# A change to a kernel

A Trainium2 kernel in raw Bass. Each change is traced through the code before it is run; then its result is given, and at the end why.

## The inputs

From the reference program:

~~~python
D_MODEL = 1024
BATCH = 1
SEQ = 256
DEPTH = 2
CTX_LEN = 256
GRID_W = 64
MLA_HEADS = 8
MLA_NOPE = 64
MLA_ROPE = 32
MLA_V = 64
MLA_QK = MLA_NOPE + MLA_ROPE
Q_LORA = 768
KV_LORA = 256
NA_HEADS = 8
NA_DIM = 64
NA_KH = 8
NA_KW = 16
D_FF = 4 * D_MODEL
N_BRANCH = 2
ROPE_BASE = 10000.0
ROPE_PAIRS = MLA_ROPE // 4
EPS = 1e-6
Q_BLOCK = 128
OFF_CQ = N_BRANCH * D_MODEL
OFF_CKV = OFF_CQ + Q_LORA
OFF_KR = OFF_CKV + KV_LORA
OFF_NA = OFF_KR + MLA_ROPE
IN_COLS = OFF_NA + 3 * NA_HEADS * NA_DIM
N_MEM = 256
GROUP_WIDTH = 512
D_MIX = 4 * GROUP_WIDTH
NORM_EPS = 1e-6
RET_HEADS = 4
RET_HEAD_DIM = 128
RET_CHUNK = 128
SSD_HEADS = 8
SSD_HEAD_DIM = 64
SSD_GROUPS = 2
SSD_STATE = 128
SSD_CONV = 4
SSD_CHUNK = 128
SSD_BC = SSD_GROUPS * SSD_STATE
SSD_CONV_DIM = GROUP_WIDTH + 2 * SSD_BC
SSD_NORM_GROUP = GROUP_WIDTH // SSD_GROUPS
DT_MIN = 1e-3
DT_MAX = 1e-1
A_INIT_MIN = 1.0
A_INIT_MAX = 16.0
SB_HEADS = 4
SB_HEAD_DIM = 128
SB_BLOCK = 128
MEM_HEADS = 4
MEM_HEAD_DIM = 128
def setup_inputs(seed=0):
    out = dict(first_inputs(seed))
    for name, value in second_inputs(seed + 1).items():
        if name != "x":
            out[name + "_2"] = value
    return out
def setup_inputs(seed=0):
    import zlib
    import numpy as np
    out = dict(_drawn_inputs(seed))
    spreads = {}
    factors = {'g_qa': 8.0,
     'g_mla_q': 8.0,
     'g_mla_k': 8.0,
     'g_na_q': 8.0,
     'g_na_k': 8.0,
     'rpb': 8.0,
     'pre_norm_g_2': 2.781,
     'post_norm_g_2': 4.782,
     'conv_b_2': 4.294,
     'd_skip_2': 200.0,
     'ssd_norm_g_2': 18.338,
     'mem_norm_g_2': 8.0}
    for name, (base, spread) in spreads.items():
        noise = np.random.default_rng([zlib.crc32(name.encode()), seed]).standard_normal(out[name].shape)
        drawn = base * np.exp(spread * noise) if base else spread * noise
        out[name] = jnp.asarray(drawn.astype(out[name].dtype))
    for name, factor in factors.items():
        out[name] = (out[name] * factor).astype(out[name].dtype)
    return out
~~~

## The kernel

This version passes the check below. Parts that the changes do not touch are left out, as marked.

~~~python
from contextlib import ExitStack
import numpy as np
import concourse.bass as bass
from concourse import mybir
F32 = mybir.dt.float32
ALU = mybir.AluOpType
ACT = mybir.ActivationFunctionType
AXX = mybir.AxisListType.X
P = 128
D, L, T, TC = 1024, 2, 256, 256
KT = D // P
TT = T + TC
QL, KVL, NH, NOPE, ROPE, VD = 768, 256, 8, 64, 32, 64
QK = NOPE + ROPE
ND = 64
FF = 4 * D
# ... lines 17 to 20 left out
GRID, KW, KH = 64, 16, 8
# ... lines 22 to 24 left out
GT = 8
NG = FF // P // GT
# ... lines 27 to 32 left out
def weight_entries():
    out = []
    def add(key, src, l, k0, nk, cols):
        out.append((key, src, l, k0, nk, cols))
    for l in range(L):
        for j in range(ADA if l == 0 else 0):
            add(("ada", l, j), "w_ada", l, 0, KT, range(256 * j, 256 * j + 256))
        for i in range(6):
            add(("cq", l, i), "w_in", l, 0, KT, range(C_CQ + P * i, C_CQ + P * i + P))
        for i in range(2):
            add(("ckv", l, i), "w_in", l, 0, KT, range(C_CKV + P * i, C_CKV + P * i + P))
        add(("kr", l), "w_in", l, 0, KT, range(C_KR, C_KR + ROPE))
# ... lines 45 to 52 stand in the diff
        for h in range(NH):
            add(("uq", l, h), "w_uq", l, 0, 6, range(QK * h, QK * h + QK))
        for j in range(ADA if l + 1 < L else 0):
            add(("ada", l + 1, j), "w_ada", l + 1, 0, KT, range(256 * j, 256 * j + 256))
        for n in range(KT):
            cols = range(P * n, P * n + P)
# ... lines 59 to 64 left out
        for g in range(NG):
# ... lines 66 to 69 left out
    for l in range(L):
# ... lines 71 to 75 left out
        for which, c0, n in (("xbc", O_XBC, 8), ("rq", O_RQ, 4), ("rk", O_RK, 4), ("sq", O_SQ, 4),
# ... lines 77 to 127 left out
def program(nc, dram, numbers):
    chunks, place = weight_chunks()
    ctx = ExitStack()
    with ctx:
# ... lines 132 to 139 left out
        def signal(name, *key, by=1):
            s = sem(name)
            count[name] += by
            assert (name, *key) not in seen, (name, *key)
            seen[(name, *key)] = count[name]
            return s, by
        def event(name, *key):
            assert not numbers or (name, *key) in numbers, (name, *key)
            return sem(name), numbers.get((name, *key), 1)
# ... lines 149 to 160 left out
        def given(ring_name, key):
            return rings[ring_name][numbers.get(("slot", ring_name, key), 0)]
        def bank(key):
            return given("bank", key)
        buffers("bank", [ctx.enter_context(nc.psum_tensor(f"bank{i}", [P, 512], F32)) for i in range(BANKS)])
# ... lines 166 to 173 left out
        sq_all = sb("sq", [P, 4, TT])
# ... lines 175 to 197 left out
        krope = prob_all
# ... lines 199 to 206 left out
        ident, ones, pair, eps, one = c("ident"), c("ones"), c("pair"), c("eps"), c("one")
        cq = lowrank[:, 0:3072].rearrange("p (k t) -> p k t", k=6)
        ckv = lowrank[:, 3072:4096].rearrange("p (k t) -> p k t", k=2)
# ... lines 210 to 212 left out
        mk = wide[:, 4096:8192].rearrange("p (h t) -> p h t", h=NH)
# ... lines 214 to 221 left out
        mem = wide[:, 0:2048].rearrange("p (k t) -> p k t", k=KT)
# ... lines 223 to 268 left out
        def _(pe):
            used = {"chunk": -1, "open": set()}
            def next_bank(*key, until):
                return take(pe, "bank", key, until)
            def weights(*key):
                i, off, nk, w = place[key]
                if i != used["chunk"]:
                    used["chunk"] = i
                    pe.wait_ge(*event(f"weights_in{slots[i][1]}", i))
                used["open"].add(i)
                return ring[:, slots[i][1], off:off + nk * w].rearrange("p (k w) -> p k w", k=nk)
# ... lines 280 to 295 left out
            def full(ins, *key):
                ins.then_inc(*signal("psum_full", *key))
                for i in used["open"]:
                    seen[("chunk_used", i)] = key
                used["open"] = set()
            def linear(out, w, src, ready=None, first=True, last=True):
                nk = w.shape[1]
                for k in range(nk):
                    if ready:
                        pe.wait_ge(*event(*ready, k))
                    mm = pe.matmul(out, w[:, k, :], src(k), start=first and k == 0, stop=last and k == nk - 1)
# ... lines 307 to 317 stand in the diff
                    return sum_squares((name, i), l, 1, w, pair)
# ... lines 319 to 330 stand in the diff
                mm = pe.matmul(ps[NOPE:QK, 0:T], c("rot")[NOPE:QK, :], src, start=True, stop=True)
                full(mm, *key)
            def value_tile(name, l, lw, src, i, t):
                w = weights(name, lw, i)
                ps = next_bank(name, l, i, t, until=("v_copied", name, l, i, t))
                for k in range(KT):
                    mm = pe.matmul(ps[:, 0:256], src(k)[:, P * t:P * t + P], w[:, k, :], start=k == 0, stop=k == KT - 1)
                full(mm, name, l, i, t)
            def values(name, l, lw, src):
                for i in range(2):
                    for t in range(2):
                        value_tile(name, l, lw, src, i, t)
            def softmax_attention(g, n, nk, score, value, until="y_copied", between=None):
                for u in range(n + 2):
                    if u < n:
                        ps = next_bank(g, "S", u, until=("exp", g, u))
                        full(score(ps, u), g, "S", u)
                        if between:
                            between(u)
                    if u >= 2:
                        pe.wait_ge(*event("probs", g, u - 2))
                        ps = next_bank(g, "T", u - 2, until=("probT", g, u - 2))
                        for k in range(nk):
                            mm = pe.transpose(ps[:, P * k:P * k + P], given("prob", (g, u - 2))[:, P * k:P * k + P], ident)
                        full(mm, g, "T", u - 2)
# ... lines 356 to 358 left out
            def one_value(g, hd, value, until):
                pe.wait_ge(*event("probT", g, 2 * hd + 1))
                ps = next_bank(g, "Y", hd, until=(until, g, hd))
                full(value(ps, hd), g, "Y", hd)
            def modulation(l, j):
                if j < ADA:
                    w = weights("ada", l, j)
                    ps = next_bank("ada", l, j, until=("ada_copied", l, j))
# ... lines 367 to 369 left out
                    full(mm, "ada", l, j)
                if j:
                    ps = next_bank("adaT", l, j - 1, until=("mod", l, j - 1))
                    row = given("tmp", ("ada", l, j - 1))
# ... lines 374 to 376 left out
                    full(mm, "adaT", l, j - 1)
            pe.wait_ge(*event("con_in"))
            for l in range(L):
                t0 = q0(l)
                cw = TT - t0
# ... lines 382 to 385 left out
                sum_squares("n1", l, KT, TT)
                for name, n, c0 in (("cq", 6, t0), ("ckv", 2, 0)):
                    for i in range(n):
                        ps = next_bank(name, l, i, until=("copied", name, l, i))
                        mm = linear(ps[:, 0:TT - c0], weights(name, l, i), lambda k: h[:, k, c0:TT], ("h", "n1", l))
                        full(mm, name, l, i)
                ps = next_bank("kr", l, 0, until=("copied", "kr", l, 0))
                full(linear(ps[NOPE:QK, :], weights("kr", l), lambda k: h[:, k, :]), "kr", l, 0)
                sum_squares("cq", l, 6, cw)
                sum_squares("ckv", l, 2, TT)
                for name, c0 in (("nq", t0), ("nk", 0)):
                    for i in range(5):
                        if i < 4:
                            ps = next_bank(name, l, i, until=("copied", name, l, i))
                            full(linear(ps[:, 0:TT - c0], weights(name, l, i), lambda k: h[:, k, c0:TT]), name, l, i)
                        if i:
                            head_sum(name, i - 1, l, TT - c0)
# ... lines 403 to 412 stand in the diff
                        value_tile("nv", l, l, lambda k: h[:, k, :], i // 4, i % 4)
                for i in range(NH + 2):
                    if i < NH:
                        ps = next_bank("mq", l, i, until=("copied", "mq", l, i))
                        mm = linear(ps[0:QK, 0:cw], weights("uq", l, i), lambda k: cq[:, k, t0:TT], ("normed", "cq", l))
                        full(mm, "mq", l, i)
                    if i < 4:
                        w = weights("uv", l)
                        ps = next_bank("mv", l, 0, i, until=("v_copied", "mv", l, 0, i))
                        for k in range(2):
                            mm = pe.matmul(ps[:, :], ckv[:, k, P * i:P * i + P], w[:, k, :], start=k == 0, stop=k == 1)
                        full(mm, "mv", l, 0, i)
                    if 0 < i <= NH:
                        head_sum("mq", i - 1, l, cw)
                    if i > 1:
                        pe.wait_ge(*event("normed", ("mq", i - 2), l, 0))
                        rotate(("qrot", l, i - 2), mq[NOPE:QK, i - 2, TC:TT], ("q_sin", l, i - 2))
                for gi, (gname, qs, ks, vs, rows, qcol, nk, _) in enumerate(groups(l)):
                    def score(ps, u):
                        a, r = rows(u // 2)
# ... lines 433 to 436 left out
                        else:
                            pe.wait_ge(*event("normed", ("nk", 3), l, 0))
# ... lines 439 to 450 left out
                    softmax_attention((gname, l), 2 * NH, nk, score, value, between=next_modulation)
                for g in groups(l):
                    pe.wait_ge(*event("y_copied", (g[0], l), NH - 1))
# ... lines 454 to 477 left out
            for lw in range(L):
# ... lines 479 to 529 left out
                for hd in range(8):
# ... lines 531 to 540 left out
                    full(mm, "ssdY", l, hd // 2) if hd % 2 else mm.then_inc(*signal("ssd_half", l, hd))
# ... lines 542 to 605 left out
                for n in range(KT):
                    ps = next_bank("out2", l, n, until=("out_copied", l, n))
                    full(linear(ps[:, 0:T], weights("out2", lw, n), y2), "out2", l, n)
                sum_squares("n4", l, KT, T)
        @block.sync
        def _(sp):
# ... lines 612 to 615 left out
            for i, (_, size) in enumerate(chunks):
                split, slot, before, _, _ = slots[i]
                if before is not None and slots[before][0]:
                    sp.wait_ge(*event("w_lo", before))
                elif before is not None:
                    sp.wait_ge(*event("psum_full", *chunk_used(before)))
# ... lines 622 to 627 left out
            sp.wait_ge(*event("x_out", 2 * L - 1, KT - 1))
# ... lines 629 to 631 left out
        def _(pool):
            for l in range(L):
                pool.wait_ge(*event("psum_full", "mq", l, NH - 1))
                pool.dma_start(bias[:, :, :, :], dram["bias"][l]).then_inc(*signal("bias_in", l, by=16))
            pool.wait_ge(*event("psum_full", "out", L - 1, KT - 1))
            pool.dma_start(con2, dram["con2"]).then_inc(*signal("con2_in", by=16))
            pool.wait_ge(*event("psum_full", "ff2", L - 1, NG - 1, KT - 1))
            pool.dma_start(mem, dram["mem"]).then_inc(*signal("mem_in", by=16))
        @block.scalar
        def _(act):
            def rms(name, l, n, rows, w, used):
                r = take(act, "rs", (name, l), used)[0:rows, 0:w]
                act.wait_ge(*event("psum_full", "ss", name, l))
# ... lines 645 to 653 stand in the diff
                act.activation(dst, bank(src_key)[:, 0:dst.shape[-1]], ACT.Copy).then_inc(*signal("v_copied", name, l, i, t))
            def modulation(l, j):
                if j < ADA:
                    row = take(act, "tmp", ("ada", l, j), ("psum_full", "adaT", l, j))
                    act.wait_ge(*event("psum_full", "ada", l, j))
                    act.activation(row[0:2, 0:256], bank(("ada", l, j))[0:2, 0:256], ACT.Copy).then_inc(*signal("ada_copied", l, j))
            def softmax(g, n, w, between=None):
                for u in range(n + 2):
                    if u < n:
                        e = take(act, "prob", (g, u), ("psum_full", g, "T", u))
                        act.wait_ge(*event("neg_max", g, u))
                        act.activation(e[:, 0:w], bank((g, "S", u))[:, 0:w], ACT.Exp, bias=stat[:, u % 4, 0:1],
# ... lines 666 to 668 left out
                    if u >= 2:
# ... lines 670 to 673 left out
                        act.activation(probT[:, (v // 2) % 2, 0:w // P, P * (v % 2):P * (v % 2) + P],
                                           bank((g, "T", v))[:, 0:w].rearrange("p (k q) -> p k q", q=P), ACT.Copy).then_inc(*signal("probT", g, v))
            split_next = {"at": 0}
            def split_weights(key, l):
                for i in range(split_next["at"], place[key][0] + 2):
                    split, slot, _, pair, before = slots[i]
# ... lines 680 to 684 left out
                    if before is not None:
                        act.wait_ge(*event("psum_full", *chunk_used(before)))
# ... lines 687 to 692 left out
                    act.activation(w_parts[pair][:, 0, 0:size], ring[:, slot, 0:size], ACT.Copy).then_inc(*signal("w_hi", i))
            act.preload_act_table_set("natural_log_exp_and_others")
            act.wait_ge(*event("par_in"))
            act.activation(silc[:, 0, :], p("c"), ACT.Exp, scale=-1.0).then_inc(*signal("c_exp"))
            act.wait_ge(*event("con_in"))
            act.wait_ge(*event("x_in"))
            for l in range(L):
# ... lines 700 to 706 stand in the diff
                    rms(name, l, D, P, TT - c0, ("scaled", name, l, KT - 1))
                    if name == "n2":
                        for k in range(KT):
                            act.wait_ge(*event("scaled", name, l, k))
                            if k == 0:
                                act.wait_ge(*event("psum_full", "g2", l, KT - 1))
                            r = given("raw", ("n2", l, k))
                            for s in ((1, 0) if c0 == 0 else (0,)):
                                cols = slice((1 - s) * TC, (1 - s) * TC + TC)
# ... lines 716 to 719 left out
                    for k in range(KT):
                        act.wait_ge(*event("scaled", name, l, k))
                        for s in ((1, 0) if c0 == 0 else (0,)):
                            cols = slice((1 - s) * TC, (1 - s) * TC + TC)
                            ins = act.activation(h[:, k, cols], h[:, k, cols], ACT.Identity,
# ... lines 725 to 730 stand in the diff
                for name, n, c0 in (("cq", 6, t0), ("ckv", 2, 0)):
                    for i in range(n):
                        act.wait_ge(*event("copied", name, l, i))
                        square(name, l, i, n, heads1[name][:, i, c0:TT])
                act.wait_ge(*event("copied", "kr", l, 0))
                act.activation(krope[NOPE:QK, 1, :], krope[NOPE:QK, 0, :], ACT.Square).then_inc(*signal("kr_squared", l))
                rms("cq", l, QL, P, cw, ("normed", "cq", l, 5))
                rms("ckv", l, KVL, P, TT, ("normed", "ckv", l, 1))
                for name, c0 in (("nq", t0), ("nk", 0)):
                    for i in range(5):
                        if i < 4:
                            act.wait_ge(*event("copied", name, l, i))
                            square((name, i), l, 0, 1, heads1[name][:, i, c0:TT])
                        if i:
                            rms((name, i - 1), l, ND, P, TT - c0, ("normed", (name, i - 1), l, 0))
# ... lines 746 to 752 stand in the diff
                        j, t = divmod(i, 4)
                        copy_values("nv", l, j, t, nv[:, t, 256 * j:256 * j + 256], ("nv", l, j, t))
                for i in range(NH + 1):
                    if i < NH:
                        act.wait_ge(*event("copied", "mq", l, i))
                        square(("mq", i), l, 0, 1, mq[0:QK, i, t0:TT], slice(0, QK))
                    if i < 4:
                        copy_values("mv", l, 0, i, mv[:, i, :], ("mv", l, 0, i))
                    if i:
                        rms(("mq", i - 1), l, QK, QK, cw, ("normed", ("mq", i - 1), l, 0))
                for gi, (gname, _, _, _, _, _, nk, _) in enumerate(groups(l)):
                    if gname == "na":
                        act.wait_ge(*event("psum_full", ("mla" if l else "mlac", l), "Y", NH - 1))
                        act.wait_ge(*event("psum_full", "nv", l, 1, 3))
                        for k in range(KT):
                            act.activation(h_parts[:, 0, k, t0:TT], h[:, k, t0:TT], ACT.Copy).then_inc(*signal("h_hi", "h", l, k))
# ... lines 769 to 771 left out
                    softmax((gname, l), 2 * NH, P * nk, next_modulation)
                split_weights(("g1", l, 0), l)
                last = ("na" if l else "nac", l)
                for k in range(KT):
                    act.wait_ge(*event("y_copied", last, NH - 1))
                    act.activation(b_parts[:, 0, k, t0:TT], yT[:, k, t0:TT], ACT.Copy).then_inc(*signal("b_hi", "y", l, k))
                for n in range(KT):
                    split_weights(("g1", l, n), l)
                    for name, other in (("g1", "mo"), ("g2", "no")):
# ... lines 781 to 783 left out
                        act.activation(e[:, 0:cw], bank((name, l, n))[:, 0:cw], ACT.Exp, scale=-1.0).then_inc(*signal("gate_exp", name, l, n))
                for k in range(KT):
                    act.wait_ge(*event("yg", l, k))
                    act.wait_ge(*event("psum_full", "no", l, KT - 1))
                    act.activation(b_parts[:, 0, k, t0:TT], yg[:, k, t0:TT], ACT.Copy).then_inc(*signal("b_hi", "yg", l, k))
# ... lines 789 to 793 left out
                for g in range(NG):
                    for n in range(GT * g, GT * g + GT):
# ... lines 796 to 800 left out
                        act.activation(b_parts[:, 0, n % GT, t0:TT], r, ACT.Copy).then_inc(*signal("b_hi", "ff", l, g, n % GT))
                    for n in range(KT):
                        split_weights(("ff2", l, g, n), l)
            def norm3(l):
                for k in range(KT):
                    if l > L:
                        act.wait_ge(*event("x_out", l - 1, k))
                    else:
                        act.wait_ge(*event("x_mlp", L - 1, NG - 1, k))
# ... lines 810 to 816 left out
            for lw in range(L):
                l = L + lw
                for i in range(4):
                    act.wait_ge(*event("psum_full", "memk", l, i))
                    act.activation(heads2["memk"][:, i, :], bank(("memk", l, i))[:, 0:T], ACT.Copy).then_inc(*signal("copied2", "memk", l, i))
# ... lines 822 to 844 left out
                def gate_exp(n):
# ... lines 846 to 848 left out
                    act.activation(e[:, 0:T], bank(("gate", l, i))[:, 0:T], ACT.Exp, scale=-1.0).then_inc(*signal("gate_exp2", l, i))
                for t in range(2):
                    copy_values("xs", l, 0, t, vals2["xs"][:, t, :], ("xsT", l, t))
                for hd in range(8):
# ... lines 853 to 855 left out
                    act.activation(e[:, 0:W2], bank(("seg", l, hd))[:, 0:W2], ACT.Exp).then_inc(*signal("seg_exp", l, hd))
                    gate_exp(hd)
                for g in range(2):
                    for k in range(2):
                        act.wait_ge(*event("ssd_gated", l, 2 * g + k))
                        square(("ssd", g), l, k, 2, y2(4 + 2 * g + k))
# ... lines 862 to 864 left out
                for hd in range(4):
                    act.wait_ge(*event("ret_centre", l, hd))
                    square(("ret", hd), l, 0, 1, y2(hd))
                for hd in range(4):
                    rms(("ret", hd), l, P, P, T, ("gated", l, hd))
                for hd in range(6):
                    if hd < 4:
                        s = take(act, "sq", ("sb", l, hd), ("psum_full", "sbT", l, hd))
                        s2 = given("sb_abs", (l, hd))
# ... lines 874 to 878 left out
                    if hd > 1:
                        z = given("work", ("sb_logit", l, hd - 2))[:, 0:W2]
# ... lines 881 to 883 left out
                for k in range(KT):
                    act.wait_ge(*event("out_copied", l, k))
                    square("n4", l, k, KT, yo[:, k, :])
                rms("n4", l, D, P, T, ("x_out", l, KT - 1))
        @block.vector
        def _(dve):
            steps = [0]
            def then(ins):
                steps[0] += 1
                ins.then_inc(*signal("vector_step", steps[0]))
                dve.wait_ge(*event("vector_step", steps[0]))
# ... lines 895 to 900 stand in the diff
            def sigmoid(e):
                then(dve.tensor_scalar(e, e, 1.0, None, ALU.add))
                then(dve.reciprocal(e, e))
            def softmax(g, n, w, biased, y_out, between=None):
                for u in range(n + 5):
                    if u < n:
                        s = bank((g, "S", u))
# ... lines 908 to 912 left out
                    if 1 <= u <= n:
# ... lines 914 to 916 left out
                        e = given("prob", (g, v))[:, 0:w]
# ... lines 918 to 933 left out
            def low_part(parts, k, src, cols, name, *key):
                dve.wait_ge(*event(f"{name}_hi", *key, k))
                dve.tensor_tensor(parts[:, 1, k, cols], src, parts[:, 0, k, cols].bitcast(F32),
# ... lines 937 to 942 left out
            for i, (name, n) in enumerate((("g_mla_q", QK), ("g_na_q", ND))):
                then(dve.tensor_scalar(gq[:, 2 * i:2 * i + 2], p(name), float(n) ** -0.5, None, ALU.mult))
            def modulation(l, j):
# ... lines 946 to 948 left out
                a = bank(("adaT", l, j))[:, 0:4].rearrange("p (n s) -> p n s", s=2)
                dve.wait_ge(*event("psum_full", "adaT", l, j))
                for s in (1, 0):
                    ins = dve.tensor_tensor(mod(l, s)[:, 2 * j:2 * j + 2], a[:, :, s], p("b_ada", l)[:, 2 * j:2 * j + 2],
                                            ALU.add)
                ins.then_inc(*signal("mod", l, j))
            for l in range(L):
                t0 = q0(l)
                cw = TT - t0
                def norm(name, c0, which):
                    dve.wait_ge(*event("rs", name, l))
                    r = given("rs", (name, l))
                    for k in range(KT):
                        for s in ((1, 0) if c0 == 0 else (0,)):
                            cols = slice((1 - s) * TC, (1 - s) * TC + TC)
                            ins = dve.scalar_tensor_tensor(h[:, k, cols], x[:, k, cols], amp[:, which, k, s:s + 1],
# ... lines 965 to 970 stand in the diff
                for which, g in ((0, "g_attn"), (1, "g_mlp")):
                    for s in range(2):
                        at = 8 + 24 * which
                        then(dve.scalar_tensor_tensor(amp[:, which, :, s], mod(l, s)[:, at:at + 8], 1.0, p(g, l),
                                                      ALU.add, ALU.mult))
                norm("n1", 0, 0)
# ... lines 977 to 982 stand in the diff
                dve.tensor_scalar(krope[NOPE:QK, 2, :], krope[NOPE:QK, 0, :], p("g_mla_k", l)[NOPE:QK, :], None,
                                      ALU.mult).then_inc(*signal("kr_gain", l))
                for name, n, c0, g in (("cq", 6, t0, "g_qa"), ("ckv", 2, 0, "g_kva")):
                    for i in range(n):
                        scale_norm(name, l, i, heads1[name][:, i, c0:TT], p(g, l)[:, i:i + 1], slice(0, P), TT - c0, (name, l))
                for name, c0 in (("nq", t0), ("nk", 0)):
                    gain = gq[:, 2 + l:3 + l] if name == "nq" else p("g_na_k", l)
                    for i in range(5):
                        if i < 4:
                            copy(name, l, i, heads1[name][:, i, c0:TT])
                        if i:
                            dve.wait_ge(*event("squared", (name, i - 1), l, 0))
                            scale_norm((name, i - 1), l, 0, heads1[name][:, i - 1, c0:TT], gain, slice(0, P), TT - c0,
                                       ((name, i - 1), l))
                kr = krope[NOPE:QK, 2, TC:TT]
                e = krope[NOPE:QK, 0, 0:T]
                dve.wait_ge(*event("psum_full", "krot", l))
                dve.wait_ge(*event("kr_squared", l))
                dve.tensor_tensor(e, bank(("krot", l))[NOPE:QK, 0:T], c("sin")[NOPE:QK, :], ALU.mult).then_inc(*signal("krot_sin", l))
                then(dve.tensor_tensor(kr, kr, c("cos")[NOPE:QK, :], ALU.mult))
                dve.wait_ge(*event("krot_sin", l))
# ... lines 1004 to 1010 stand in the diff
                        r = given("rs", (("mk", v), l))
                        dve.scalar_tensor_tensor(mk[0:NOPE, v, :], mk[0:NOPE, v, :], p("g_mla_k", l)[0:NOPE, :],
                                                 r[0:NOPE, :], ALU.mult, ALU.mult)
                        dve.tensor_tensor(mk[NOPE:QK, v, :], krope[NOPE:QK, 2, :], r[NOPE:QK, :], ALU.mult).then_inc(*signal("k_ready", l, v))
                for i in range(NH + 2):
                    if i < NH:
                        copy("mq", l, i, mq[0:QK, i, t0:TT], slice(0, QK))
                    if 0 < i <= NH:
                        v = i - 1
                        scale_norm(("mq", v), l, 0, mq[0:QK, v, t0:TT], gq[0:QK, l:l + 1], slice(0, QK), cw, (("mq", v), l))
                    if i > 1:
                        v = i - 2
                        e = krope[NOPE:QK, 0, T * (v % 2):T * (v % 2) + T]
                        q = mq[NOPE:QK, v, TC:TT]
                        dve.wait_ge(*event("psum_full", "qrot", l, v))
                        dve.tensor_tensor(e, bank(("qrot", l, v))[NOPE:QK, 0:T], c("sin")[NOPE:QK, :], ALU.mult).then_inc(*signal("q_sin", l, v))
                        then(dve.tensor_tensor(q, q, c("cos")[NOPE:QK, :], ALU.mult))
                        dve.wait_ge(*event("q_sin", l, v))
                        dve.tensor_tensor(q, q, e, ALU.add).then_inc(*signal("roped", "mq", l, v))
                for gi, (gname, _, _, _, _, qcol, nk, y0) in enumerate(groups(l)):
                    def y_out(hd):
                        r = slice(VD * (hd % 2), VD * (hd % 2) + VD)
                        dve.wait_ge(*event("psum_full", (gname, l), "Y", hd))
                        dve.tensor_copy(yT[r, y0 + hd // 2, qcol:qcol + T], bank(((gname, l), "Y", hd))[r, 0:T]).then_inc(*signal("y_copied", (gname, l), hd))
                    if gname == "na":
                        for k in range(KT):
                            low_part(h_parts, k, h[:, k, t0:TT], slice(t0, TT), "h", "h", l)
# ... lines 1038 to 1041 left out
                    softmax((gname, l), 2 * NH, P * nk, gname == "na", y_out, next_modulation)
                split_weights(("g1", l, 0))
                for k in range(KT):
                    dve.wait_ge(*event("b_hi", "y", l, k))
                    ins = dve.tensor_tensor(b_parts[:, 1, k, t0:TT], yT[:, k, t0:TT],
                                            b_parts[:, 0, k, t0:TT].bitcast(F32), ALU.subtract)
                    ins.then_inc(*(signal("b_lo", "y", l, k) if k < 4 else signal("b_lo", "y4", l, k - 4)))
                for n in range(KT):
                    es = []
                    for name, other in (("g1", "mo"), ("g2", "no")):
                        split_weights((name, l, n))
                        e = given("tmp", (name, l, n))[:, 0:cw]
# ... lines 1054 to 1056 left out
                        dve.tensor_tensor(e, e, bank((other, l, n))[:, 0:cw], ALU.mult).then_inc(*signal("merged", other, l, n))
# ... lines 1058 to 1060 left out
                for k in range(KT):
                    low_part(b_parts, k, yg[:, k, t0:TT], slice(t0, TT), "b", "yg", l)
                def residual(n, base, done, *key):
                    dve.wait_ge(*event("psum_full", *key))
                    for s in ((1, 0) if t0 == 0 else (0,)):
                        cols = slice((1 - s) * TC, (1 - s) * TC + TC)
                        ins = dve.scalar_tensor_tensor(
                            x[:, n, cols], bank(key)[:, cols.start - t0:cols.stop - t0],
                            mod(l, s)[:, base + n:base + n + 1], x[:, n, cols], ALU.mult, ALU.add)
                    ins.then_inc(*signal(done, *key[1:]))
# ... lines 1071 to 1076 stand in the diff
                        r = take(dve, "raw", ("n2", l, k), ("h_lo", "n2", l, k))
                        for s in ((1, 0) if t0 == 0 else (0,)):
                            cols = slice((1 - s) * TC, (1 - s) * TC + TC)
                            ins = dve.scalar_tensor_tensor(
                                r[:, cols], x[:, k, cols], amp[:, 1, k, s:s + 1],
                                given("rs", ("n2", l))[:, cols.start - t0:cols.stop - t0], ALU.mult, ALU.mult)
                        ins.then_inc(*signal("scaled", "n2", l, k))
                    if k:
                        v = k - 1
                        r = given("raw", ("n2", l, v))
                        dve.wait_ge(*event("h_hi", "n2", l, v))
                        for s in ((1, 0) if t0 == 0 else (0,)):
                            cols = slice((1 - s) * TC, (1 - s) * TC + TC)
                            ins = dve.scalar_tensor_tensor(h_parts[:, 1, v, cols], r[:, cols], mod(l, s)[:, 24 + v:25 + v],
                                                           h_parts[:, 0, v, cols].bitcast(F32), ALU.add, ALU.subtract)
                        ins.then_inc(*signal("h_lo", "n2", l, v))
                for g in range(NG):
                    for n in range(GT * g, GT * g + GT + 1):
                        if n < GT * g + GT:
                            split_weights(("ff1", l, n))
                            r = take(dve, "raw", ("ff", l, n), ("b_lo", "ff", l, g, n % GT))[:, t0:TT]
                            dve.wait_ge(*event("psum_full", "ff1", l, n))
                            dve.tensor_scalar(r, bank(("ff1", l, n))[:, 0:cw], 0.0, None, ALU.max).then_inc(*signal("relu", l, n))
                        if n > GT * g:
                            v = (n - 1) % GT
                            low_part(b_parts, v, given("raw", ("ff", l, n - 1))[:, t0:TT], slice(t0, TT), "b", "ff", l, g)
# ... lines 1103 to 1108 stand in the diff
                    dve.scalar_tensor_tensor(h2[:, k, :], x2[:, k, :], p("pre", l - L)[:, k:k + 1],
                                             given("rs", ("n3", l))[:, 0:T], ALU.mult, ALU.mult).then_inc(*signal("h2", l, k))
            def memory_gain(l):
                for k in range(KT):
# ... lines 1113 to 1118 stand in the diff
                                  ALU.mult).then_inc(*signal("mem_normed", k))
            dve.wait_ge(*event("con2_in"))
            dve.wait_ge(*event("mem_normed", KT - 1))
            memory_gain(L)
            for lw in range(L):
                l = L + lw
# ... lines 1125 to 1127 left out
                for t in range(2):
                    dve.tensor_tensor(delta[:, 0, 8 * t:8 * t + 8], bank(("dt", l))[:, 8 * t:8 * t + 8],
# ... lines 1130 to 1132 left out
                def conv_silu(i):
                    e = given("tmp", ("conv", l, i))[:, 0:T]
# ... lines 1135 to 1137 left out
                for i in range(9):
                    if i < 8:
                        dve.wait_ge(*event("psum_full", "xbc", l, i))
                        dve.tensor_copy(conv_in[:, i, :], bank(("xbc", l, i))[:, 0:T]).then_inc(*signal("copied", "xbc", l, i))
                        dve.wait_ge(*event("copied", "xbc", l, i))
# ... lines 1143 to 1145 left out
                        for j in range(1, 4):
                            ins = dve.scalar_tensor_tensor(xbc[:, i, j:T], conv_in[:, i, 0:T - j], taps[:, 3 - j:4 - j],
# ... lines 1148 to 1151 left out
                for name in ("rq", "rk"):
                    for i in range(4):
                        ps = bank((name, l, i))
# ... lines 1155 to 1166 left out
                def gate_silu(n):
# ... lines 1168 to 1171 left out
                    dve.tensor_tensor(gate[:, i, :], e, bank(("gate", l, i))[:, 0:T], ALU.mult).then_inc(*signal("gated_in", "gate", l, i))
                for g in range(2):
                    dve.wait_ge(*event("psum_full", "cb", l, g))
                    dve.tensor_tensor(cbm[:, g, :], bank(("cb", l, g))[:, 0:W2], c2("causal"), ALU.mult).then_inc(*signal("cb_masked", l, g))
# ... lines 1176 to 1182 left out
                def ssd_y(j):
                    dve.wait_ge(*event("psum_full", "ssdY", l, j))
                    dve.scalar_tensor_tensor(y2(4 + j), xbc[:, j, :], p("d_skip", lw)[:, j:j + 1],
                                                 bank(("ssdY", l, j))[:, 0:T], ALU.mult, ALU.add).then_inc(*signal("ssd_skip", l, j))
# ... lines 1187 to 1205 left out
                for g in range(2):
                    dve.wait_ge(*event("rs", ("ssd", g), l))
                    for k in range(2):
                        j = 2 * g + k
                        dve.scalar_tensor_tensor(y2(4 + j), y2(4 + j), p("ssd", lw)[:, j:j + 1],
                                                     given("rs", (("ssd", g), l))[:, 0:T], ALU.mult, ALU.mult).then_inc(*signal("gated", l, 4 + j))
                for hd in range(5):
# ... lines 1213 to 1218 left out
                    if hd:
                        dve.wait_ge(*event("psum_full", "retY", l, hd - 1))
                        dve.tensor_copy(y2(hd - 1), bank(("retY", l, hd - 1))[:, 0:T]).then_inc(*signal("ret_y", l, hd - 1))
# ... lines 1222 to 1225 left out
                for hd in range(4):
                    dve.wait_ge(*event("rs", ("ret", hd), l))
                    dve.wait_ge(*event("squared", ("ret", hd), l, 0))
                    then(dve.tensor_tensor(y2(hd), y2(hd), given("rs", (("ret", hd), l))[:, 0:T], ALU.mult))
                    dve.tensor_tensor(y2(hd), y2(hd), gate[:, hd, :], ALU.mult).then_inc(*signal("gated", l, hd))
                for hd in range(7):
                    if hd < 4:
                        z = take(dve, "work", ("sb_logit", l, hd), ("psum_full", "sbY", l, hd))[:, 0:W2]
                        dve.wait_ge(*event("psum_full", "sbS", l, hd))
                        dve.tensor_scalar(z, bank(("sbS", l, hd))[:, 0:W2], float(P) ** -0.5, None,
# ... lines 1236 to 1239 left out
                    if 0 < hd < 5:
                        v = hd - 1
                        z = given("work", ("sb_logit", l, v))[:, 0:W2]
                        s = given("sq", ("sb", l, v))[:, 0:W2]
# ... lines 1244 to 1247 left out
                    if 1 < hd < 6:
                        v = hd - 2
                        z = given("work", ("sb_logit", l, v))[:, 0:W2]
                        dve.wait_ge(*event("psum_full", "sbT", l, v))
                        then(dve.scalar_tensor_tensor(z, bank(("sbT", l, v))[:, 0:W2], -1.0, z, ALU.mult, ALU.add))
                        dve.tensor_tensor(z, z, c2("neg"), ALU.add).then_inc(*signal("sb_tail", l, v))
                    if hd > 2:
                        v = hd - 3
                        dve.wait_ge(*event("psum_full", "sbY", l, v))
                        dve.tensor_tensor(y2(8 + v), bank(("sbY", l, v))[:, 0:T], gate[:, 8 + v, :],
                                          ALU.mult).then_inc(*signal("gated", l, 8 + v))
                def y_out(hd):
                    dve.wait_ge(*event("psum_full", ("memory", l), "Y", hd))
                    dve.tensor_tensor(y2(12 + hd), bank((("memory", l), "Y", hd))[:, 0:T], gate[:, 12 + hd, :],
                                          ALU.mult).then_inc(*signal("mem_gated", ("memory", l), hd))
                softmax(("memory", l), 8, T, False, y_out)
# ... lines 1264 to 1269 stand in the diff
                for k in range(KT):
# ... lines 1271 to 1276 stand in the diff
        v = np.asarray(v, np.float32)
        return v.reshape(-1, P).T
    def pad(v):
        out = np.zeros((P, v.shape[0]), np.float32)
        out[:v.shape[1]] = v.T
        return out
# ... lines 1283 to 1286 left out
    for entries, size in chunks:
        parts.append(np.concatenate([
            a[src][l, k0:k0 + P * nk][:, list(cc)].reshape(nk, P, len(cc)).transpose(1, 0, 2).reshape(P, -1)
            for _, src, l, k0, nk, cc in entries], axis=1).ravel())
# ... lines 1291 to 1293 left out
    params = {
# ... lines 1295 to 1298 left out
        "pre": cols(a["pre_norm_g_2"]), "post": cols(a["post_norm_g_2"]), "mem": cols(a["mem_norm_g_2"]),
        "ssd": cols(a["ssd_norm_g_2"]),
        "conv_w": a["conv_w_2"].reshape(L, 4, 8, P).transpose(3, 0, 2, 1).reshape(P, -1),
# ... lines 1302 to 1307 left out
    rows = T // GRID
    q, k = np.arange(T)[:, None], np.arange(T)[None, :]
    qr, qc, kr, kc = q // GRID, q % GRID, k // GRID, k % GRID
    kh = min(KH, rows)
    r_start = np.clip(qr - kh // 2, 0, rows - kh)
    c_start = np.clip(qc - KW // 2, 0, GRID - KW)
    inside = (kr >= r_start) & (kr < r_start + kh) & (kc >= c_start) & (kc < c_start + KW)
    dr = np.clip(kr - qr + KH - 1, 0, 2 * KH - 2)
# ... lines 1316 to 1373 left out
~~~

## The check

Each version is built for the chip and then run in the instruction-level simulator with its race detector on. The run must end, and the outputs must be finite and agree with the reference within bounds. A version can fail by a data race, a semaphore race, a deadlock, NaN or inf, wrong values, a read of memory that it has not written, or a refusal by the build. The simulator fills memory that was never written with NaN and refuses most reads of bytes that still belong to an earlier tile.

## Change 1, to the kernel above

~~~diff
--- before.py
+++ after.py
@@ -45,8 +45,8 @@
         for which, c0 in (("nq", C_NA), ("nk", C_NA + 512)):
             for i in range(4):
                 add((which, l, i), "w_in", l, 0, KT, range(c0 + P * i, c0 + P * i + P))
-        for h in range(NH):
-            add(("uk", l, h), "w_ukv", l, 0, 2, range(P * h, P * h + NOPE))
+        for i in range(NH // 2):
+            add(("uk", l, i), "w_ukv", l, 0, 2, [P * h + e for h in (2 * i, 2 * i + 1) for e in range(NOPE)])
         add(("uv", l), "w_ukv", l, 0, 2, [P * h + NOPE + e for h in range(NH) for e in range(VD)])
         for i in range(2):
             add(("nv", l, i), "w_in", l, 0, KT, range(C_NA + 1024 + 256 * i, C_NA + 1280 + 256 * i))
@@ -307,11 +307,13 @@
                 return mm
             def sum_squares(name, l, n, w, stationary=ones):
                 ps = next_bank("ss", name, l, until=("rs_log", name, l))
-                for k in range(n):
-                    pe.wait_ge(*event("squared", name, l, k))
-                    mm = pe.matmul(ps[:, 0:w], stationary, given("sq", (name, l, k))[:, 0:w], start=k == 0, stop=k == n - 1)
-                    if k < n - 1:
-                        mm.then_inc(*signal("square_used", name, l, k))
+                if n > 2:
+                    pe.wait_ge(*event("square_used", name, l, n - 3))
+                for k in range(max(0, n - 2), n):
+                    if k == n - 1 or n <= 2:
+                        pe.wait_ge(*event("squared", name, l, k))
+                    mm = pe.matmul(ps[:, 0:w], stationary, given("sq", (name, l, k))[:, 0:w],
+                                   start=k == max(0, n - 2), stop=k == n - 1)
                 full(mm, "ss", name, l)
             def head_sum(name, i, l, w):
                 if name in ("nq", "nk"):
@@ -319,12 +321,7 @@
                 ps = next_bank("ss", (name, i), l, until=("rs_log", (name, i), l))
                 s = given("sq", ((name, i), l, 0))
                 pe.wait_ge(*event("squared", (name, i), l, 0))
-                if name == "mk":
-                    pe.matmul(ps[0:QK, 0:w], ones[0:NOPE, 0:QK], s[0:NOPE, 0:w], start=True, stop=False)
-                    pe.wait_ge(*event("kr_squared", l))
-                    mm = pe.matmul(ps[0:QK, 0:w], ones[NOPE:QK, 0:QK], krope[NOPE:QK, 1, TT - w:TT], start=False, stop=True)
-                else:
-                    mm = pe.matmul(ps[0:QK, 0:w], ones[0:QK, 0:QK], s[0:QK, 0:w], start=True, stop=True)
+                mm = pe.matmul(ps[0:QK, 0:w], ones[0:QK, 0:QK], s[0:QK, 0:w], start=True, stop=True)
                 full(mm, "ss", (name, i), l)
             def rotate(key, src, until):
                 ps = next_bank(*key, until=until)
@@ -403,10 +400,10 @@
                 pe.wait_ge(*event("kr_gain", l))
                 rotate(("krot", l), krope[NOPE:QK, 2, TC:TT], ("krot_sin", l))
                 for i in range(NH + 1):
-                    if i < NH:
-                        ps = next_bank("mk", l, i, until=("copied", "mk", l, i))
-                        mm = linear(ps[0:NOPE, :], weights("uk", l, i), lambda k: ckv[:, k, :], ("normed", "ckv", l))
-                        full(mm, "mk", l, i)
+                    if i < NH and i % 2 == 0:
+                        ps = next_bank("mk", l, i // 2, until=("copied", "mk", l, i + 1))
+                        mm = linear(ps[:, :], weights("uk", l, i // 2), lambda k: ckv[:, k, :], ("normed", "ckv", l))
+                        full(mm, "mk", l, i // 2)
                     if i:
                         head_sum("mk", i - 1, l, TT)
                     if i < NH:
@@ -645,9 +642,12 @@
                 act.activation(r, bank(("ss", name, l))[0:rows, 0:w], ACT.Ln, bias=eps[0:rows, :], scale=1.0 / n).then_inc(*signal("rs_log", name, l))
                 act.wait_ge(*event("rs_log", name, l))
                 act.activation(r, r, ACT.Exp, scale=-0.5).then_inc(*signal("rs", name, l))
-            def square(name, l, k, n, src, rows=slice(0, P)):
-                until = ("square_used", name, l, k) if k < n - 1 else ("psum_full", "ss", name, l)
+            def square(name, l, k, n, src, rows=slice(0, P), kr=False):
+                until = ("square_used", name, l, k) if k < n - 2 else ("psum_full", "ss", name, l)
                 s = take(act, "sq", (name, l, k), until)
+                if kr:
+                    act.wait_ge(*event("kr_squared", l))
+                    act.activation(s[NOPE:QK, :], krope[NOPE:QK, 1, :], ACT.Copy)
                 act.activation(s[rows, 0:src.shape[-1]], src, ACT.Square).then_inc(*signal("squared", name, l, k))
             def copy_values(name, l, i, t, dst, src_key):
                 act.wait_ge(*event("psum_full", *src_key))
@@ -700,7 +700,7 @@
                 t0 = q0(l)
                 cw = TT - t0
                 def norm(name, c0, base):
-                    for k in range(KT if name == "n1" else 0):
+                    for k in range(KT if name == "n1" and l else 0):
                         if l:
                             act.wait_ge(*event("x_mlp", l - 1, NG - 1, k))
                         square(name, l, k, KT, x[:, k, c0:TT])
@@ -725,6 +725,8 @@
                                                  bias=mod(l, s)[:, base + k:base + k + 1])
                         ins.then_inc(*signal("h", name, l, k))
                 if l == 0:
+                    for k in range(KT):
+                        square("n1", 0, k, KT, x[:, k, :])
                     for j in range(ADA):
                         modulation(0, j)
                 norm("n1", 0, 0)
@@ -746,7 +748,7 @@
                 for i in range(NH + 1):
                     if i < NH:
                         act.wait_ge(*event("copied", "mk", l, i))
-                        square(("mk", i), l, 0, 1, mk[0:NOPE, i, :], slice(0, NOPE))
+                        square(("mk", i), l, 0, 1, mk[0:NOPE, i, :], slice(0, NOPE), kr=i < 4)
                     if i:
                         rms(("mk", i - 1), l, QK, QK, TT, ("k_ready", l, i - 1))
                     if i < NH:
@@ -895,6 +897,14 @@
             def copy(name, l, i, dst, rows=slice(0, P)):
                 dve.wait_ge(*event("psum_full", name, l, i))
                 dve.tensor_copy(dst, bank((name, l, i))[rows, 0:dst.shape[-1]]).then_inc(*signal("copied", name, l, i))
+            def add_square(name, l, k, w):
+                s, before = (given("sq", (name, l, j))[:, 0:w] for j in (k, k - 1))
+                dve.wait_ge(*event("squared", name, l, k))
+                if k > 1:
+                    dve.wait_ge(*event("square_used", name, l, k - 2))
+                else:
+                    dve.wait_ge(*event("squared", name, l, 0))
+                dve.tensor_tensor(s, s, before, ALU.add).then_inc(*signal("square_used", name, l, k - 1))
             def scale_norm(name, l, k, dst, gain, rows, w, slot, last=True):
                 dve.wait_ge(*event("rs", *slot))
                 dve.scalar_tensor_tensor(dst, dst, gain, given("rs", slot)[rows, 0:w], ALU.mult, ALU.mult).then_inc(*signal("normed", name, l, k))
@@ -965,6 +975,8 @@
                                                            r[:, cols.start - c0:cols.stop - c0], ALU.mult, ALU.mult)
                         ins.then_inc(*signal("scaled", name, l, k))
                 if l == 0:
+                    for k in range(1, KT - 1):
+                        add_square("n1", 0, k, TT)
                     for j in range(ADA + 1):
                         modulation(0, j)
                 dve.wait_ge(*event("mod", l, ADA - 1))
@@ -977,6 +989,8 @@
                 for name, n, c0 in (("cq", 6, t0), ("ckv", 2, 0)):
                     for i in range(n):
                         copy(name, l, i, heads1[name][:, i, c0:TT])
+                        if name == "cq" and i > 1:
+                            add_square("cq", l, i - 1, cw)
                 dve.wait_ge(*event("psum_full", "kr", l, 0))
                 dve.tensor_copy(krope[NOPE:QK, 0, :], bank(("kr", l, 0))[NOPE:QK, :]).then_inc(*signal("copied", "kr", l, 0))
                 dve.wait_ge(*event("copied", "kr", l, 0))
@@ -1004,7 +1018,9 @@
                 then(dve.tensor_tensor(kr, kr, e, ALU.add))
                 for i in range(NH + 1):
                     if i < NH:
-                        copy("mk", l, i, mk[0:NOPE, i, :], slice(0, NOPE))
+                        r = slice(NOPE * (i % 2), NOPE * (i % 2) + NOPE)
+                        dve.wait_ge(*event("psum_full", "mk", l, i // 2))
+                        dve.tensor_copy(mk[0:NOPE, i, :], bank(("mk", l, i // 2))[r, :]).then_inc(*signal("copied", "mk", l, i))
                     if i:
                         v = i - 1
                         dve.wait_ge(*event("rs", ("mk", v), l))
@@ -1071,6 +1087,8 @@
                 for n in range(KT):
                     split_weights(("out", l, n))
                     residual(n, 16, "x_attn", "out", l, n)
+                    if n > 1:
+                        add_square("n2", l, n - 1, cw)
                 dve.wait_ge(*event("rs", "n2", l))
                 for k in range(KT + 1):
                     if k < KT:
@@ -1103,6 +1121,8 @@
                     for n in range(KT):
                         split_weights(("ff2", l, g, n))
                         residual(n, 40, "x_mlp", "ff2", l, g, n)
+                        if g == NG - 1 and n > 1:
+                            add_square("n1" if l + 1 < L else "n3", l + 1, n - 1, TT if l + 1 < L else T)
             def norm3(l):
                 dve.wait_ge(*event("rs", "n3", l))
                 for k in range(KT):
@@ -1113,6 +1133,8 @@
                     dve.tensor_scalar(memn[:, k, :], mem[:, k, :], p("mem", l - L)[:, k:k + 1], None,
                                       ALU.mult).then_inc(*signal("memn", l, k))
             norm3(L)
+            for k in range(1, KT - 1):
+                add_square("mem", 2, k, T)
             dve.wait_ge(*event("rs", "mem", 2))
             for k in range(KT):
                 dve.tensor_tensor(mem[:, k, :], mem[:, k, :], given("rs", ("mem", 2))[:, 0:T],
@@ -1264,6 +1286,8 @@
                 for n in range(KT):
                     dve.wait_ge(*event("psum_full", "out2", l, n))
                     dve.tensor_copy(yo[:, n, :], bank(("out2", l, n))[:, 0:T]).then_inc(*signal("out_copied", l, n))
+                    if n > 1:
+                        add_square("n4", l, n - 1, T)
                 if l < 2 * L - 1:
                     memory_gain(l + 1)
                 dve.wait_ge(*event("rs", "n4", l))
@@ -1271,6 +1295,8 @@
                     then(dve.scalar_tensor_tensor(yo[:, k, :], yo[:, k, :], p("post", lw)[:, k:k + 1],
                                                   given("rs", ("n4", l))[:, 0:T], ALU.mult, ALU.mult))
                     dve.tensor_tensor(x2[:, k, :], x2[:, k, :], yo[:, k, :], ALU.add).then_inc(*signal("x_out", l, k))
+                    if l + 1 < 2 * L and k > 1:
+                        add_square("n3", l + 1, k - 1, T)
     return seen
 def lay_out(a):
     def cols(v):
~~~

### Trace

1. The diff, hunk by hunk.
 - `weight_entries`: eight `uk` entries of 64 columns become four of 128.
 - `sum_squares`: PE multiplies only squares n-2 and n-1, waiting on `square_used` n-3.
 - `head_sum`: the two-matmul `mk` branch on `krope` goes; one matmul over 96 rows of an `sq` slot.
 - PE `mk` loop: one bank per head pair, released by `copied` of head i+1.
 - `square`: release rule moves to k < n-2; optional ACT copy of `krope` row 1 into rows 64:96.
 - ACT `n1` at l=0: squares move ahead of `modulation`.
 - ACT `mk`: `kr=i < 4`.
 - DVE: new `add_square`, and calls for `n1`, `cq`, `n2`, `n3`, `mem`, `n4`; the `mk` copy takes a partition half.

2. Count of `square_used`. For n=8, the adds run k=1..6 and `signal("square_used", name, l, k - 1)` gives 0..5; PE waits for n-3 = 5. For `cq`, n=6: `i > 1` gives i=2..5, so k=1..4, signals 0..3, and PE waits for 3. The residual, `n4` and `x_out` loops with n or k from 2 to 7 give k=1..6. For n=2 (`ckv`, `ssd`), `n > 2` is false, both squares are waited for, and `k < n - 2` never holds, so both slots are released by `psum_full`. For n=1, `range(max(0, -1), 1)` is one trip with start and stop true. Every wait has a signal. PE no longer increments this semaphore; the printed increments all come from DVE, so no two engines mix in its count.

3. Data in the `sq` slots (four, from `sq_all`). Add k=1 waits for squares 1 and 0, writes slot 1, signals 0. Add 2 waits `squared` 2 and `square_used` 0, which is add 1's completion; slot 1 is read finished. Add 6 waits `squared` 6 and `square_used` 4, and signals 5. PE reads slot of 6 after 5, and 7 after its own `squared`. The Trainium skill (the VectorE page) warns that a same-engine read after write needs a semaphore; `dve.wait_ge(*event("square_used", name, l, k - 2))` supplies it.
 Reuse: square 4 takes slot 0 after `square_used` 0, that is after add 1 has read it. Square 7 takes slot 3 after `square_used` 3, add 4's read. `cq` 2 takes the slot of `n1` 6 after `psum_full` of `ss`. No overwrite is early.

4. Does the early add block at l=0? ACT issues squares 0..3, square 4 waits for add 1, which needs squares 0 and 1 only. DVE runs the six adds before `modulation`, ACT the eight squares before its own. The sum so far needs nothing of `modulation`. `c_exp` is issued earlier on ACT. No cycle.

5. `cq`: DVE copies 0, 1, 2, then add 1 waits for `squared` 1, needing `copied` 1 and the slot of `n1` 5, released by `square_used` 5. Square 2 needs `psum_full` of `n1`, already past. Square 4 waits for `square_used` 0, given after copy 2, so it precedes copy 4 without harm. The last add, 4, comes after copy 5 and waits for square 4. Closed.

6. `mk` pairs. PE at i=0 fills a bank of [128, 512] F32, exactly 2 KiB, at i=2, 4, 6 the next. Columns are head 2i first, then 2i+1; DVE reads `r = slice(NOPE * (i % 2), ...)`, 0:64 or 64:128, into `mk[0:NOPE, i, :]`. Input and output start in different quadrants, but the Trainium skill keeps R per input memory and W per output memory, so a differing start only holds the instruction; only two SBUF inputs are at issue for a hang, and here the one input is PSUM. Signals for `psum_full` 0..3 match `i // 2`. Head 3's copy follows DVE's wait for `rs` of head 1, which needs PE's `ss` at i=2, right after the pair's matmul. Nothing in that chain needs the bank back. Weight totals are equal: 4·256 = 8·128 columns. The chunk cut is left out.

7. Rows 64:96 of the slots. For i=0..3 ACT waits `kr_squared` and copies krope row 1, 512 wide; then `Square` writes rows 0:64 and carries the signal. Is the unsignalled copy covered? ScalarE is strict FIFO by the Trainium skill's PSUM page, and the signal is on the last ACTIVATE; the printed `h` activations of `norm` use the same shape of signalling, one increment after two writes read by PE. For i=4..7 the rows must survive: between these squares ACT issues only `rms` (ring `rs`) and `copy_values`, none taking `sq`, so eight consecutive takes over four slots hit each slot twice. `Square` writes only rows 0:64. PE then contracts 96 rows with `ones[0:QK, 0:QK]`, giving the old sum. At l=1 the copies are repeated. This assumes slots in rotation; `take` is left out. Removal of the PE read of `krope` row 1 loses no order: the later `prob` writes come from ACT, after its own copies, behind many waits for PE.

8. `n2`: the ACT lines that square are left out. The adds lag one trip behind the residual, and each needs only `x_attn` of n-1. A loop that squares as `x_attn` arrives satisfies them.

9. Does `ff2` close a cycle? DVE at g=NG-1, n=2 now waits for `squared` 1 of the next norm, which ACT issues after all its `split_weights(("ff2", l, g, n), l)`. ACT's splits wait for `psum_full` of an earlier chunk, and PE needs DVE's low parts. An `ada` entry alone is 8·256 = 2048 columns, an `ff2` entry 8·128 = 1024, so a chunk able to hold `ada` holds two `ff2` entries, and eight entries span about four chunks, C0..C0+3. ACT splits run up to `place[key][0] + 1`. If DVE's `split_weights` looks ahead likewise, it has done C0+2 at n=2. ACT's C0+3 with two buffer pairs would wait for C0+1 (n=2, 3), whose low parts are done. Even one chunk further waits for C0+2, done too. PE can fill those banks ahead. The pair count and DVE's split are left out, so this stays the widest doubt, with no printed line that fails.

10. `n3` at l=2: ACT squares after `x_mlp` k, DVE adds after residual n; `n4` likewise after `out_copied`. `n3` at l=3: DVE's add after `x_out` 2 needs ACT to be past the `memk` copies of layer 3; these need `memn`, which `memory_gain(l + 1)` gives before the `rs` wait of `n4`, hence before the adds. `mem`: the adds follow `norm3(L)`; ACT's order of `mem` squares is left out; the release of square 4 needs only that ACT's `rms` of `n3` precede them.

11. Widths: `n1` TT, `cq` and `n2` cw, `n3`, `mem`, `n4` T, each equal to the printed `sum_squares` or `rms` width. The add's two SBUF inputs both start at partition 0, so the two-quadrant hang does not apply.

12. Weighing: no printed line gives a race, a missing signal or a wrong sum. The riskiest new access is PE's read of rows 64:96 for heads 4..7, closed by `square(..., slice(0, NOPE), kr=i < 4)` with four slots; the riskiest wait is step 9's. The forecast is a pass, with a deadlock at the `ff2` splits as the main alternative.

Verdict before the run: it passes the check (chance of passing: 84 in 100).

### Result

The version passed the check. It also gave the right result on a Trainium2 chip.

## Why change 1 passed

A near version deadlocked:

~~~text
DeadlockException: Deadlock detected!
simulate(): machine quiescent with 6 timeline(s) still parked — deadlock:
  Core 0: PE waits for DVE, DVE waits for ACT, ACT waits for PE.
  Core 0: PE is stuck at I-127 (EventSemaphore, just before kernel.py:373): mod (Sem109) is 0 and must be >= 1. DVE I-14472 (TensorTensor, kernel.py:960) would add 1, but comes 13 instructions after I-14453, where DVE is stuck; 47 more instructions would add to it.
[cut]
~~~

From that version to this one:

~~~diff
--- before.py
+++ after.py
@@ -701,5 +701,5 @@
                 cw = TT - t0
                 def norm(name, c0, base):
-                    for k in range(KT if name == "n1" else 0):
+                    for k in range(KT if name == "n1" and l else 0):
                         if l:
                             act.wait_ge(*event("x_mlp", l - 1, NG - 1, k))
@@ -726,4 +726,6 @@
                         ins.then_inc(*signal("h", name, l, k))
                 if l == 0:
+                    for k in range(KT):
+                        square("n1", 0, k, KT, x[:, k, :])
                     for j in range(ADA):
                         modulation(0, j)
~~~

The easiest place to break is the start of layer 0, where three queues meet. DVE now runs `add_square("n1", 0, k, TT)` for k = 1 to 6 before its `modulation(0, j)` loop, and each add waits for `squared`. PE's modulation loop needs `mod` from DVE to free its banks, and ACT's needs `psum_full` from PE.

The line that keeps it right is ACT's `square("n1", 0, k, KT, x[:, k, :])`, placed before ACT's own modulation. With `KT if name == "n1" and l else 0`, `norm` does not square layer 0 a second time. The early squares need `x`, which `x_in` announces, and from square 4 on a slot that DVE's adds release; they need nothing of the modulation. Square 4 needs add 1, which needs squares 0 and 1, so the two queues advance together.

The near version left the squares inside `norm`, after `modulation`. Its message shows PE at I-127 with `mod` at 0. DVE would raise it at I-14472, 13 instructions after I-14453, where DVE is stuck, likely on a `squared` wait. ACT waits for PE, likely on a `psum_full` of the modulation.

The deciding rule comes from the code and the message: each queue issues in order, so a wait placed ahead of work that its own producer needs closes a cycle. The passing run and the correct chip result fit this.

The trace in hindsight. The forecast was right. Step 4 decided it: "The sum so far needs nothing of `modulation`", with ACT's squares ahead of its own loop. Step 12 ranked other places as riskier.

Step 11 is false where it says "each equal to the printed `sum_squares` or `rms` width". Such a width is printed for `n1`, `cq` and `n4`; no `sum_squares` or `rms` call is printed for `n3` or `mem`, and the argument `c0` of `n2`'s `norm` call is left out.

Steps 7 and 3 assumed the slot rotation; step 8, step 9's chunk sizes and split order, and step 10's ACT order rested on left-out lines. The run settles that none of these deadlocks or spoils the result here.

To carry over. When part of a reduction moves to another engine ahead of that engine's existing loop, check that the producer's queue issues the inputs before its own part of that loop, and follow every wait round all three queues.
